# A change to a kernel

A Trainium2 kernel in raw Bass. Each change is traced through the code before it is run; then its result is given, and at the end why.

## The inputs

From the reference program:

~~~python
D_MODEL = 1024
BATCH = 1
SEQ = 256
DEPTH = 2
DEC_BATCH = 8
DEC_SEQ = 1
PAST_LEN = 2048
PAGE_SIZE = 128
N_AB = (DEPTH + 1) // 2
N_C = DEPTH // 2
D_A = D_MODEL // 2
A_GROUPS = 8
CONV_W = 3
HEAD_B = 64
D_B = D_MODEL // 2
H_B = D_B // HEAD_B
R_DECAY = 64
R_AAA = 64
R_GATE = 128
P_B = 3 * D_B + R_DECAY + R_AAA + R_GATE
P_AB = 3 * D_A + P_B
GN_EPS = 64e-5
D_C = D_MODEL
CHUNK = 128
C_GROUPS = 8
C_GROUP_CH = D_C // C_GROUPS
N_EXPERTS = 64
TOP_K = 8
N_GROUPS = 8
TOPK_GROUPS = 4
EXPERTS_PER_GROUP = N_EXPERTS // N_GROUPS
D_EXPERT = 256
D_SHARED = 256
ROUTE_SCALE = 2.5
EPS = 1e-6
kernel_name = 'hybrid_conv_rwkv7_gmlp_moe_adaln_step'
~~~

The reference program's inputs, by name, type and shape:

~~~text
x_prompt: float32 [1, 256, 1024]
x_sample: float32 [8, 1, 1024]
c_prompt: float32 [1, 1024]
c_sample: float32 [8, 1024]
state_conv: float32 [1, 8, 2, 512]
state_shift: float32 [1, 8, 1792]
state_wkv: float32 [1, 8, 8, 64, 64]
w_mod: float32 [2, 1024, 6144]
b_mod: float32 [2, 6144]
norm_g: float32 [2, 4, 1024]
ab_w_in: float32 [1, 1024, 3328]
ab_conv_w: float32 [1, 3, 512]
ab_mu: float32 [1, 1792]
ab_w0: float32 [1, 512]
ab_w_decay_up: float32 [1, 64, 512]
ab_a0: float32 [1, 512]
ab_a_up: float32 [1, 64, 512]
ab_g_up: float32 [1, 128, 512]
ab_k_k: float32 [1, 512]
ab_k_a: float32 [1, 512]
ab_r_k: float32 [1, 8, 64]
ab_gn_g: float32 [1, 512]
ab_gn_b: float32 [1, 512]
ab_w_out: float32 [1, 1024, 1024]
gm_w_in: float32 [1, 1024, 2048]
gm_b_in: float32 [1, 2048]
gm_ln_g: float32 [1, 1024]
gm_ln_b: float32 [1, 1024]
gm_w_s: float32 [1, 8, 128, 128]
gm_b_s: float32 [1, 8, 128]
gm_w_out: float32 [1, 1024, 1024]
moe_w_router: float32 [2, 1024, 64]
moe_b_router: float32 [2, 64]
moe_w_gate: float32 [2, 64, 1024, 256]
moe_w_up: float32 [2, 64, 1024, 256]
moe_w_down: float32 [2, 64, 256, 1024]
moe_ws_gate: float32 [2, 1024, 256]
moe_ws_up: float32 [2, 1024, 256]
moe_ws_down: float32 [2, 256, 1024]
~~~

## The kernel

This version passes the check below. Parts that the changes do not touch are left out, as marked.

~~~python
from contextlib import ExitStack
import numpy as np
import concourse.bass as bass
from concourse import mybir
F32 = mybir.dt.float32
ALU = mybir.AluOpType
ACT = mybir.ActivationFunctionType
AX = mybir.AxisListType
P = 128
D = 1024
DT = D // P
NPR, NSA = 256, 8
T = NPR + NSA
NSEQ = 1 + NSA
DA = DB = 512
H, HD = 8, 64
QT = DB // P
PB = 3 * DB + 256
PBT = PB // P
PROJ = 3 * DA + PB
PROJT = PROJ // P
CH = 64
NCH = NPR // CH
NE, DE = 64, 256
NG, TOPG = 8, 4
TR = T // 3
EPS, GN_EPS = 1e-6, 64e-5
ROUTE_SCALE = 2.5
BIG = 1e30
EMH = float(np.exp(-0.5))
UNIT = 2048
MSLOTS = 5
ESLOTS = 12
ONE = 1
CAP = 64
MAXR = -(-T // CAP)
PROJ_ORDER = [12, 6, 7, 8, 9, 10, 11, 0, 1, 4, 5, 2, 3]
PROJ_TILE = [2 * u + i for u in PROJ_ORDER for i in range(2)]
MOD_PART = 2 * DT
NMOD = 6 * DT
MOD_AT = [8, 11, 15, 18, 21, 24, 27, 30, 33, 36, 39, 42, 45, 48]
NPAIR = NE // 2
EBODY = 4
NTURN = NPAIR // EBODY
PU = 6
RU = NPAIR * PU
SEL_R = NPAIR + 2
HROW = D + NE
NO_ROW = 1000
GAT_R = SEL_R // 2 * 16
XT_R = 2 * (NPAIR + 1)
CB_R = DT * (NPAIR + 1)
C_ID, C_ONE, C_BLK, C_UPS, C_UPI, C_LOS, C_LV0T, C_LV = 0, 128, 256, 384, 512, 640, 768, 896
C_TRI = C_LV + 6 * 128
C_IOTA = C_TRI + 64
C_UPT = C_IOTA + T
C_UPF = C_UPT + P
NCONST = C_UPF + P
V_BMOD, V_NG = 0, 12 * DT
V_VEC = V_NG + 8 * DT
V_GVEC = V_VEC + 54
V_SHIFT = V_GVEC + 40
V_CONV = V_SHIFT + PBT * NSA
V_BROUT = V_CONV + 2 * QT * NSA
V_ROUTER = V_BROUT + 2 * NE
V_LORA = V_ROUTER + 2 * DT * NE
V_GUP = V_LORA + DB
NSMALL = V_GUP + DB
def shape_constants():
    c = np.zeros((P, NCONST), np.float32)
    i = np.arange(P)
    same = (i[:, None] // CH) == (i[None, :] // CH)
    c[:, C_ID:C_ID + P] = np.eye(P)
    c[:, C_ONE:C_ONE + P] = 1.0
    c[:, C_BLK:C_BLK + P] = same
    c[:, C_UPS:C_UPS + P] = same & (i[:, None] < i[None, :])
    c[:, C_UPI:C_UPI + P] = same & (i[:, None] <= i[None, :])
    c[:, C_LOS:C_LOS + P] = same & (i[:, None] > i[None, :])
    for k in range(6):
        b = 1 << k
        m = ((i[:, None] // (2 * b)) == (i[None, :] // (2 * b))) & (i[:, None] // b % 2 == 0) & (i[None, :] // b % 2 == 1)
        c[:, C_LV + k * P:C_LV + (k + 1) * P] = m
        if k == 0:
            c[:, C_LV0T:C_LV0T + P] = m.T
    g = np.arange(8)
    c[:, C_TRI:C_TRI + 64] = (g[None, :] < g[:, None]).reshape(1, 64)
    c[:, C_IOTA:C_IOTA + T] = np.arange(T) - NO_ROW
    c[:, C_UPF:C_UPF + P] = i[:, None] <= i[None, :]
    c[:, C_UPT:C_UPT + P] = i[:, None] < i[None, :]
    return c
def laid_out(w):
    tiles = lambda a, *axes: np.asarray(a).reshape(*axes)
    small = np.zeros((P, NSMALL), np.float32)
    def put(at, a):
        a = a.reshape(P, -1)
        small[:, at:at + a.shape[1]] = a
        return at + a.shape[1]
# ... lines 98 to 117 left out
    made = {
        "small": small,
        "xT": tiles(x, T, P, DT).transpose(1, 2, 0),
        "cT": tiles(c, NSEQ, P, DT).transpose(1, 2, 0),
        "w_mod": tiles(w["w_mod"], 2, P, DT, 3, 2, 4, 32, DT).transpose(0, 3, 2, 1, 5, 4, 7, 6).reshape(NMOD, P, UNIT),
        "ab_w_in": columns(w["ab_w_in"], 256).reshape(-1, P, UNIT),
        "ab_w_out": rows(w["ab_w_out"]).reshape(4, P, UNIT),
# ... lines 125 to 128 left out
def build(nc, ins, outs):
# ... lines 130 to 132 left out
    vec_scratch = nc.dram_tensor("vec_scratch", (NSA, 6, DB), F32).ap()
    out_scratch = nc.dram_tensor("out_scratch", (NSA * H, HD), F32).ap()
    with ExitStack() as ctx:
        def sb(name, shape):
            return ctx.enter_context(nc.sbuf_tensor(name, shape, F32))
        def sem(name):
            return ctx.enter_context(nc.semaphore(name))
# ... lines 140 to 143 left out
        K = sb("K", [P, NCONST])
# ... lines 145 to 148 left out
        psum = ctx.enter_context(nc.psum_tensor("psum", [P, 8, 512], F32))
# ... lines 150 to 165 left out
            def __init__(self, base, size):
                self.base, self.at, self.size = base, 0, size
            def take(self, *shape):
                n = int(np.prod(shape))
                v = self.base[:, self.at:self.at + n]
                self.at += n
                assert self.at <= self.size, self.at
                if len(shape) == 2:
                    v = v.rearrange("p (a b) -> p a b", a=shape[0])
                if len(shape) == 3:
                    v = v.rearrange("p (a b c) -> p a b c", a=shape[0], b=shape[1])
                return v
# ... lines 178 to 189 left out
        PC = side_mem[:, 0:16].rearrange("p (c q) -> p c q", c=NCH)
# ... lines 191 to 205 left out
        XY = flat(26, 34)[:, 0:2048].rearrange("p (m h t) -> p m h t", m=2, h=H)
        X = XY[:, 0]
        Y = (XY[:, 1], flat(52, 56)[:, 0:1024].rearrange("p (h t) -> p h t", h=H))
        Z = flat(34, 38)[:, 0:1024].rearrange("p (h t) -> p h t", h=H)
# ... lines 210 to 221 left out
        ACT_NORMS, DVE_NORMS = (2, 4, 6), (0, 1, 3, 5, 7)
        def squares(k):
            return arena[:, 12 * T:20 * T].rearrange("p (c t) -> p c t", c=DT) if k == 1 else hT
# ... lines 225 to 254 left out
        csum, cmax, cthr = me.take(3), me.take(1), me.take(4)
        ssil, shid = me.take(2, T), me.take(2, T)
        mx = Arena(arena, 17600)
        mx.at = DT * T
        xo = mx.take(3, D)
        S = {}
        def signals(*names):
            for n in names:
                S[n] = sem(n)
        signals("const_in", "const2_in", "c_in", "x_in", "small_in", "small2_in", "swkv_in", "gmisc_in")
        signals("vec", "pool_step", "store", "conv_out", "shift_out")
        signals("c_zero", "c_sb", "mod_mm", "mod_row", "mod_set")
        signals("sq_ready", "sq_act", "ss_mm", "sd_ready", "y_done", "norm_half", "h_ready", "h_act")
        signals("proj_mm", "proj_sb", "mixed", "tail_ready", "tail_tr", "tail_sb", "conv_done", "zeros")
        signals("lora_in", "lora_mm", "lora_sb", "cs_ready", "exp_step", "exp_ready", "kksq_ready", "kkss_mm", "kknorm",
                "rk_ready", "rk_mm", "pad_ready", "ops_ready", "tok_tr", "tok_sb")
        signals("gram_mm", "gram_sb", "xy0", "z_mm", "z_sb", "d_mm", "xy", "rhs_mm", "rhs_sb", "u_mm", "u_sb",
                "o_mm", "o_sb", "s_mm", "s_sb", "wkv_tr", "wkv_sb", "rwkv_free")
        signals("svec_tr", "svec_sb", "svec_out", "svec_in", "samp_out", "samp_in", "samp_tr", "samp_sb")
        signals("gn_mm", "gn_c", "gn_sd", "yab_ready", "out_mm", "out_sb")
        signals("z_mm1", "z_sb1", "vmu_mm", "vc_ready", "vvar_mm", "ln_sd", "v_ready", "ws_tr", "ws_sb", "vt_tr", "vt_sb",
                "vs_sb", "vs_stored", "sg_mm", "sg_ready")
        signals("logit_mm", "score_ready", "mask_ready", "rank_mm", "htr_mm", "htr_sb", "htok_out",
                "sh_mm", "sh_act", "sh_hid", "shd_mm", "shd_sb", "fin_tr", "fin_sb")
        signals("round_set", "sel", "slot_tr", "selT_sb", "idx", "gather_go", "comb_ready", "gat_a", "gat_b", "xt_mm", "xt_sb", "wt_set", "gsil", "ghid",
                "ht_mm", "ht_sb", "os_a", "os_b", "cb_mm", "cb_add", "unit_used", "idxf", "next")
        mload = [sem(f"mload{i}") for i in range(MSLOTS)]
        eload = [sem(f"eload{i}") for i in range(ESLOTS)]
        h_rows = [nc.dram_tensor(f"h_rows{l}", (T, HROW), F32).ap() for l in range(2)]
        nrounds = ctx.enter_context(nc.sbuf_tensor("nrounds", [P, 2], mybir.dt.int32))
        rounds = sb("rounds", [P, 2])
        slot_idx = ctx.enter_context(nc.sbuf_tensor("slot_idx", [P, 4], mybir.dt.uint32))
        so_tok = s_tmp[0:NSA].rearrange("p i j -> p (i j)")[:, 0:DB]
        def back_bank(c):
            return 5 + (c + 1) % 3
        def gram_bank(g):
            return g % 4 if g < 4 or 10 <= g < 14 else 4 + g % 2 if g < 10 else 4 + g % 4
        svec_tok = [(v, n, b.rearrange("p (v n) -> p v n", v=n)) for v, n, b in (
            (0, 2, tmp[0:NSA].rearrange("p a t -> p (a t)")[:, 0:2 * DB]),
            (2, 2, outT[0:NSA].rearrange("p a t -> p (a t)")[:, 0:2 * DB]),
            (4, 1, Uz[0:NSA, 0]), (5, 1, rhs_s[0:NSA]))]
        mix_units, mod_unit, proj_unit = [], [], []
        def mod_loads(a, b):
            for u in range(a, b):
                mod_unit.append(len(mix_units))
                mix_units.append(("mod", w_mod[u], 4))
        mod_loads(0, MOD_AT[0])
        for u in range(PROJT // 2):
            proj_unit.append(len(mix_units))
            mix_units.append(("proj", ab_w_in[PROJ_ORDER[u]], DT))
            mod_loads(MOD_AT[u], MOD_AT[u + 1])
        U_ABO = len(mix_units)
        for u in range(4):
            mix_units.append(("abo", ab_w_out[u], 2))
        def shared_units(l):
            mix_units.append(("shg", moe_ws_gate[l].rearrange("(p c) f -> p (c f)", c=DT), DT))
            mix_units.append(("shu", moe_ws_up[l].rearrange("(p c) f -> p (c f)", c=DT), DT))
            mix_units.append(("shd", moe_ws_down[l].rearrange("(p j) n -> p (j n)", j=2), 2))
        shared_units(0)
        N0 = len(mix_units)
        for u in (4, 5, 6, 7, 0, 1, 2, 3):
            mix_units.append(("gmi", gm_w_in[u], DT))
        for u in range(4):
            mix_units.append(("gmo", gm_w_out[u], 2))
        shared_units(1)
        N1 = len(mix_units)
        U_GMI, U_GMO = N0, N0 + 8
        U_SH = (N0 - 3, N1 - 3)
        def mix_view(n):
            return ring[:, n % MSLOTS, :].rearrange("p (a n) -> p a n", a=mix_units[n][2])
        def eslot(j):
            return (j + PU) % ESLOTS
        block = ctx.enter_context(nc.Block())
        @block.sync
        def _(sp):
            def load(dst, src, s):
                sp.dma_start(dst, src).then_inc(S[s], 16)
            load(cin, c_T, "c_in")
            load(xT[:, :, :], x_T, "x_in")
            load(K[:, 0:C_BLK], constants[:, 0:C_BLK], "const_in")
            def wait_used(n):
                kind, l = mix_units[n][0], int(n >= N0)
                if kind == "mod":
                    sp.wait_ge(S["mod_mm"], mod_unit.index(n) + 1)
                elif kind == "proj":
                    sp.wait_ge(S["proj_mm"], 2 * (proj_unit.index(n) + 1))
                elif kind == "gmi":
                    sp.wait_ge(S["z_mm1"], 2 * (n - U_GMI + 1))
                elif kind in ("abo", "gmo"):
                    sp.wait_ge(S["out_mm"], 8 * (l + 1))
                elif kind in ("shg", "shu"):
                    sp.wait_ge(S["sh_mm"], 2 * l + (1 if kind == "shg" else 2))
                else:
                    sp.wait_ge(S["shd_mm"], 8 * (l + 1))
            def mix_load(n):
                if n >= MSLOTS:
                    wait_used(n - MSLOTS)
                sp.dma_start(ring[:, n % MSLOTS, :], mix_units[n][1]).then_inc(mload[n % MSLOTS], 16)
            for n in range(MSLOTS):
                mix_load(n)
            load(small[:, 0:V_ROUTER], small_v[:, 0:V_ROUTER], "small_in")
            for n in range(MSLOTS, 16):
                mix_load(n)
# ... lines 358 to 364 left out
            def expert_load(l, pair2, j):
                sp.dma_start(ring[:, eslot(j), :], expert_src(l, pair2 + (j // PU * 2 + j % 2), j % PU // 2)).then_inc(eload[eslot(j)], 16)
# ... lines 367 to 384 left out
            def expert_src(l, e, kind):
                w = (moe_w_gate, moe_w_up, moe_w_down)[kind]
                src = w[l, e] if isinstance(e, int) else w[l, bass.ds(e, 1)].rearrange("o a b -> (o a) b")
                return src.rearrange("(p c) n -> p (c n)", p=P)
            def free_slots(l):
                for j in range(PU):
                    expert_load(l, 0, j)
                expert_load(l, 0, PU + MSLOTS)
# ... lines 393 to 406 left out
            def load(dst, src, s):
                pool.dma_start(dst, src).then_inc(S[s], 16)
# ... lines 409 to 437 left out
            def step(i):
                n[0] += 1
                i.then_inc(S["pool_step"], 1)
                pool.wait_ge(S["pool_step"], n[0])
# ... lines 442 to 445 left out
            def row_sums(out):
                for n in (32, 16, 8, 4, 2):
                    step(nc.gpsimd.tensor_tensor(t[:, :, 0:n], t[:, :, 0:n], t[:, :, n:2 * n], ALU.add))
                step(nc.gpsimd.tensor_tensor(out, t[:, :, 0], t[:, :, 1], ALU.add))
# ... lines 450 to 482 left out
                def gather(jj, count):
                    pool.wait_ge(S["idx"], count)
                    pool.sem_inc(S["gather_go"], 1)
                    pool.indirect_dma_start(xg[jj % 2], None, h_rows[l], bass.IndirectOffsetOnAxis(slot_idx[:, jj:jj + 1], 0),
                                            bounds_check=T - 1, oob_is_err=False).then_inc(S["gat_" + "ab"[jj % 2]], 16)
                def first_pairs(r):
                    for j in range(2):
                        if not isinstance(r, int):
                            pool.wait_ge(S["xt_mm"], r * XT_R)
                        gather(j, r * SEL_R + (j + 1))
# ... lines 493 to 518 left out
        def _(pe):
            def mm(out, lhsT, rhs, start=True, stop=True):
                return nc.tensor.matmul(out, lhsT, rhs, start=start, stop=stop)
            def tr(out, in_):
                return nc.tensor.transpose(out, in_, ident[0:in_.shape[0], 0:in_.shape[0]])
            def arrived(n):
                pe.wait_ge(mload[n % MSLOTS], 16 * (n // MSLOTS + 1))
            def sum_squares(k):
                for c in range(DT):
                    if k in ACT_NORMS:
                        pe.wait_ge(S["sq_act"], DT * ACT_NORMS.index(k) + c + 1)
                    else:
                        pe.wait_ge(S["sq_ready"], DT * DVE_NORMS.index(k) + c + 1)
                    last = mm(psum[:, 7, 0:T], ones, squares(k)[:, c, :], c == 0, c == DT - 1)
                last.then_inc(S["ss_mm"], 1)
            def mod_units(a, b):
                for u in range(a, b):
                    g, c = u // DT, u % DT
                    arrived(mod_unit[u])
                    if c == 0 and g >= 2:
                        pe.wait_ge(S["mod_row"], g - 1)
                    w = mix_view(mod_unit[u])
                    for j in range(4):
                        last = mm(psum[32 * j:32 * j + 32, 6 + g % 2, :], cT[:, c, :], w[:, j, :], c == 0, c == DT - 1)
                    last.then_inc(S["mod_mm"], 1)
            pe.wait_ge(S["c_sb"], 1)
            mod_units(0, 2)
            pe.wait_ge(S["const_in"], 16)
            sum_squares(0)
            mod_units(2, MOD_AT[0])
            pe.wait_ge(S["sd_ready"], 1)
            pe.wait_ge(S["h_ready"], 1)
# ... lines 551 to 555 left out
                        last = tr(psum[0:NSEQ, 2 + q // 4, (q % 4) * P:(q % 4 + 1) * P], pb[:, q, NPR - 1:T])
                    last.then_inc(S["tail_tr"], 1)
                elif pos == 16:
                    pe.wait_ge(S["small2_in"], 16)
                    pe.wait_ge(S["lora_in"], 2)
                    pe.wait_ge(S["tail_sb"], 1)
                    for q in range(QT):
                        last = mm(psum[:, 2 + q, 0:T], lora[0:64, q * P:(q + 1) * P], xm[0:64, 12, :])
                    last.then_inc(S["lora_mm"], 1)
                elif pos == 17:
                    pe.wait_ge(S["lora_sb"], 1)
                    for q in range(QT):
                        last = mm(psum[:, 2 + q, 0:T], lora[64:128, q * P:(q + 1) * P], xm[64:128, 12, :])
                    last.then_inc(S["lora_mm"], 1)
                elif pos == 18:
                    pe.wait_ge(S["lora_sb"], 2)
                    for q in range(QT):
                        last = mm(psum[:, 2 + q, 0:T], gup[:, q * P:(q + 1) * P], xm[:, 13, :])
                    last.then_inc(S["lora_mm"], 1)
                elif pos == 20:
                    pe.wait_ge(S["lora_sb"], 3)
                    pe.wait_ge(S["kksq_ready"], 1)
                    for q in range(QT):
                        last = mm(psum[:, 2 + q, 0:T], blk, tmp[:, q, :])
                    last.then_inc(S["kkss_mm"], 1)
                elif pos == 22:
                    pe.wait_ge(S["kknorm"], 1)
                    pe.wait_ge(S["rk_ready"], 1)
                    for q in range(QT):
                        last = mm(psum[:, 2 + q, 0:T], blk, bonus[:, q, :])
                    last.then_inc(S["rk_mm"], 1)
            for pos in range(PROJT):
                m, n = PROJ_TILE[pos], proj_unit[pos // 2]
                if pos % 2 == 0:
                    arrived(n)
                if pos >= 2:
                    pe.wait_ge(S["proj_sb"], pos - 1)
                w = mix_view(n)
                for c in range(DT):
                    last = mm(psum[:, pos % 2, 0:T], w[:, c, (m % 2) * P:(m % 2 + 1) * P], hT[:, c, :], c == 0, c == DT - 1)
                last.then_inc(S["proj_mm"], 1)
                if pos % 2:
                    mod_units(MOD_AT[pos // 2], MOD_AT[pos // 2 + 1])
                beside_projection(pos)
            pe.wait_ge(S["proj_sb"], PROJT)
            pe.wait_ge(S["pad_ready"], 1)
            pe.wait_ge(S["exp_ready"], 1)
            for v, src in enumerate((r_, cs, kh, v_, kk, bb)):
                for q in range(QT):
                    last = tr(psum[0:NSA, v, q * P:(q + 1) * P], src[:, q, NPR:T])
            last.then_inc(S["svec_tr"], 1)
            pe.wait_ge(S["mod_row"], 5)
            pe.wait_ge(S["tail_ready"], 1)
            for q in range(QT):
                last = tr(psum[0:10, 6, q * P:(q + 1) * P], conv_in[:, 8 + q, NPR - 2:T])
            last.then_inc(S["tail_tr"], 1)
            pe.wait_ge(S["svec_sb"], 1)
            pe.wait_ge(S["pad_ready"], 2)
            for t in range(2):
                for v, src in enumerate((v_, bb, kh)):
                    for q in range(QT):
                        last = tr(psum[:, 3 * t + v, q * P:(q + 1) * P], src[:, q, t * P:(t + 1) * P])
            last.then_inc(S["tok_tr"], 1)
            pe.wait_ge(S["tail_sb"], 2)
            pe.wait_ge(S["ops_ready"], 1)
            pe.wait_ge(S["tok_sb"], 2)
            pairs = ((Az, bb), (bb, Az), (kh, Az), (bb, Rz), (kh, Rz))
            def side(a, h, t):
                return a[:, h if a.shape[1] == H else h // 2, t * P:(t + 1) * P]
            def gram_products(t, m):
                for hh in range(2):
                    g = t * 10 + m * 2 + hh
                    if 6 <= g < 10:
                        pe.wait_ge(S["gram_sb"], g - 1)
                    elif g >= 18:
                        pe.wait_ge(S["gram_sb"], g - 3)
                    for h in range(4 * hh, 4 * hh + 4):
                        last = mm(psum[:, gram_bank(g), (h % 4) * P:(h % 4 + 1) * P], side(pairs[m][0], h, t), side(pairs[m][1], h, t))
                    last.then_inc(S["gram_mm"], 1)
            def level_z(t, k):
                for hh in range(2):
                    n = t * 10 + (k - 1) * 2 + hh
                    if n >= 2:
                        pe.wait_ge(S["xy"], n - 1)
                    for h in range(4 * hh, 4 * hh + 4):
                        last = mm(psum[:, 2 * hh, (h % 4) * P:(h % 4 + 1) * P], L1[:, h, :], Y[t][:, h, :])
                    last.then_inc(S["z_mm"], 1)
            def level_d(t, k):
                for hh in range(2):
                    pe.wait_ge(S["z_sb"], t * 10 + (k - 1) * 2 + hh + 1)
                    for h in range(4 * hh, 4 * hh + 4):
                        last = mm(psum[:, 2 * hh, (h % 4) * P:(h % 4 + 1) * P], X[:, h, :], Z[:, h, :])
                    for h in range(4 * hh, 4 * hh + 4):
                        if k == 5:
                            break
                        last = mm(psum[:, 2 * hh + 1, (h % 4) * P:(h % 4 + 1) * P], Z[:, h, :], X[:, h, :])
                    last.then_inc(S["d_mm"], 1)
            def chunk_rhs(c):
                t, p0, par = c // 2, 64 * (c % 2), c % 2
                if c >= 1:
                    pe.wait_ge(S["s_sb"], c)
                for h in range(H):
                    o = psum[p0:p0 + 64, 6, h * 64:(h + 1) * 64]
                    if c >= 1:
                        mm(o, Az[:, h, c * CH:(c + 1) * CH], S0T[:, h // 2, :], True, False)
                    last = mm(o, L2T[:, h, p0:p0 + 64], Vz[:, par, t, h * 64:(h + 1) * 64], c == 0, True)
                last.then_inc(S["rhs_mm"], 1)
            def chunk_u(c):
                pe.wait_ge(S["rhs_sb"], c + 1)
                p0 = 64 * (c % 2)
                for h in range(H):
                    last = mm(psum[p0:p0 + 64, 7, h * 64:(h + 1) * 64], Y[c // 2][:, h, p0:p0 + 64], rhs_s[:, h * 64:(h + 1) * 64])
                last.then_inc(S["u_mm"], 1)
            def chunk_out(c):
                pe.wait_ge(S["u_sb"], c + 1)
                t, p0, par = c // 2, 64 * (c % 2), c % 2
                for h in range(H):
                    ps = slice(64 * (h % 2), 64 * (h % 2) + 64)
                    o = psum[ps, 4, (h // 2) * 64:(h // 2 + 1) * 64]
                    if c >= 1:
                        mm(o, S0T[:, h // 2, :], Rz[:, h, c * CH:(c + 1) * CH], True, False)
                    mm(o, Uz[:, par, h * 64:(h + 1) * 64], R1T[:, h, p0:p0 + 64], c == 0, False)
                    last = mm(o, Vz[:, par, t, h * 64:(h + 1) * 64], R2T[:, h, p0:p0 + 64], False, True)
                last.then_inc(S["o_mm"], 1)
                for h in range(H):
                    ps = slice(64 * (h % 2), 64 * (h % 2) + 64)
                    o = psum[ps, 5, (h // 2) * 64:(h // 2 + 1) * 64]
                    mm(o, Btok[:, t, h * 64:(h + 1) * 64], Uz[:, par, h * 64:(h + 1) * 64], True, False)
                    last = mm(o, Ktok[:, t, h * 64:(h + 1) * 64], Vz[:, par, t, h * 64:(h + 1) * 64], False, True)
                last.then_inc(S["s_mm"], 1)
            pe.wait_ge(S["zeros"], 6)
            gram_products(0, 0)
            gram_products(0, 1)
            pe.wait_ge(S["xy0"], 2)
            for k in range(1, 6):
                level_z(0, k)
                if k <= 3:
                    gram_products(0, k + 1)
                level_d(0, k)
            pe.wait_ge(S["xy"], 10)
            gram_products(1, 0)
            gram_products(1, 1)
            pe.wait_ge(S["xy0"], 4)
            pe.wait_ge(S["gram_sb"], 10)
            level_z(1, 1)
            chunk_rhs(0)
            level_d(1, 1)
            pe.wait_ge(S["mod_row"], 6)
            chunk_u(0)
            level_z(1, 2)
            chunk_out(0)
            level_d(1, 2)
            chunk_rhs(1)
            level_z(1, 3)
            chunk_u(1)
            level_d(1, 3)
            chunk_out(1)
            level_z(1, 4)
            pe.wait_ge(S["s_sb"], 2)
            gram_products(1, 2)
            level_d(1, 4)
            gram_products(1, 3)
            level_z(1, 5)
            gram_products(1, 4)
            level_d(1, 5)
            pe.wait_ge(S["gram_sb"], 20)
            pe.wait_ge(S["xy"], 20)
            for c in (2, 3):
                chunk_rhs(c)
                chunk_u(c)
                chunk_out(c)
            pe.wait_ge(S["s_sb"], NCH)
            for q in range(QT):
                last = tr(psum[0:64, 0, q * P:(q + 1) * P], S0T[:, q, :])
            last.then_inc(S["wkv_tr"], 1)
            pe.wait_ge(S["samp_in"], 16)
            for q in range(QT):
                last = tr(psum[:, 1, q * NSA:(q + 1) * NSA], so_tok[:, q * P:(q + 1) * P])
            last.then_inc(S["samp_tr"], 1)
            pe.wait_ge(S["wkv_sb"], 1)
            pe.wait_ge(S["samp_sb"], 1)
            for q in range(QT):
                last = mm(psum[:, q, 0:T], blk, outT[:, q, :])
            last.then_inc(S["gn_mm"], 1)
            arrived(U_ABO)
            arrived(U_ABO + 1)
            def mixer_a_part(tiles):
                for m in tiles:
                    for q in range(QT):
                        mm(psum[:, 4 + m, 0:T], mix_view(U_ABO + q // 2)[:, q % 2, m * P:(m + 1) * P], y_a[:, q, :], q == 0, False)
            mixer_a_part((0, 1))
            pe.wait_ge(S["gn_c"], 1)
            for q in range(QT):
                last = mm(psum[:, q, 0:T], blk, tmp[:, q, :])
# ... lines 750 to 754 left out
                def add(m, sources):
                    for q in sources:
                        if l == 1 and m == 0:
                            pe.wait_ge(S["sg_ready"], q + 1)
                        last = mm(psum[:, (m + 4) % 8, 0:T], mix_view(u0 + q // 2)[:, q % 2, m * P:(m + 1) * P], rhs[:, q, :], q == 0, q == 7)
                    return last
# ... lines 761 to 781 left out
                def shared_in(b, n):
                    arrived(n)
                    for j in range(2):
                        for c in range(DT):
                            last = mm(psum[:, b + j, 0:T], mix_view(n)[:, c, j::2], hT[:, c, :], c == 0, c == DT - 1)
                    last.then_inc(S["sh_mm"], 1)
# ... lines 788 to 801 left out
                def slots():
                    for t in range(3):
                        last = tr(psum[:, 4, t * TR:(t + 1) * TR], slotsel[0:TR, t].rearrange("p a s -> p (a s)"))
                    last.then_inc(S["slot_tr"], 1)
                def first_slots(r, j):
                    pe.wait_ge(S["sel"], r * SEL_R + (j + 1))
                    if j:
                        pe.wait_ge(S["selT_sb"], r * SEL_R + j)
                    slots()
# ... lines 811 to 824 left out
                def rows_in(x, back_done):
                    for half in range(2):
                        if half:
                            pe.wait_ge(S["cb_add"], back_done)
                        for c in range(4 * half, 4 * half + 4):
                            last = tr(psum[:, 4 + half, (c % 4) * P:(c % 4 + 1) * P], x[:, c * P:(c + 1) * P])
                        last.then_inc(S["xt_mm"], 1)
# ... lines 832 to 840 left out
                            def arrived_units(kind):
                                for e in range(2):
                                    pe.wait_ge(eload[s0 + 2 * kind + e], r * (RU // ESLOTS * 16) + i * 32 + 16 * (b // 2 + 1))
                            def product(kind):
                                arrived_units(kind)
                                for c in range(DT):
                                    for e in range(2):
                                        x = mm(psum[64 * e:64 * e + 64, kind, 0:DE], xgT[:, c, 64 * e:64 * e + 64],
                                               ring[:, s0 + 2 * kind + e, c * DE:(c + 1) * DE], c == 0, c == DT - 1)
                                        if c == DT - 1:
                                            x.then_inc(S["unit_used"], 1)
# ... lines 852 to 957 left out
            def f(out, in_, func, **kw):
                return nc.scalar.activation(out, in_, func, **kw)
            def root(k):
                act.wait_ge(S["ss_mm"], k + 1)
                f(rstd[:, :], psum[:, 7, 0:T], ACT.Sqrt, bias=eps[:, 0:1]).then_inc(S["sd_ready"], 1)
            def pre(k):
                for c in range(DT):
                    act.wait_ge(S["y_done"], DT * (k // 2 - 1) + c + 1)
                    f(hT[:, c, :], xT[:, c, :], ACT.Square, scale=D ** -0.5).then_inc(S["sq_act"], 1)
                root(k)
                sh, sc = mod[:, k // 4, 3 * (k // 2 % 2)], mod[:, k // 4, 3 * (k // 2 % 2) + 1]
                act.wait_ge(S["norm_half"], k // 2)
                for c in range(4):
                    last = f(hT[:, c, 0:NPR], hT[:, c, 0:NPR], ACT.Identity, bias=sh[:, c, 0:1], scale=sc[:, c, 0:1])
                last.then_inc(S["h_act"], 1)
# ... lines 973 to 1023 left out
            def outputs(l, y):
                for m in range(DT):
                    act.wait_ge(S["out_mm"], 8 * l + m + 1)
                    f(y[:, m, :], psum[:, (m + 4) % 8, 0:T], ACT.Copy).then_inc(S["out_sb"], 1)
# ... lines 1028 to 1043 left out
                def slot_tokens(jj):
                    f(selT[jj], psum[:, 4, 0:T], ACT.Copy).then_inc(S["selT_sb"], 1)
# ... lines 1046 to 1053 left out
                def rows_in(base):
                    for half in range(2):
                        act.wait_ge(S["xt_mm"], base + (half + 1))
                        f(xgT[:, half * 4:half * 4 + 4, :], psum[:, 4 + half, :].rearrange("p (c s) -> p c s", c=4), ACT.Copy).then_inc(S["xt_sb"], 1)
# ... lines 1058 to 1111 left out
        def _(dve):
            V = nc.vector
            done = [0]
            def v(i):
                done[0] += 1
                i.then_inc(S["vec"], 1)
                dve.wait_ge(S["vec"], done[0])
            def over(col, n):
                return col.unsqueeze(len(col.shape)).broadcast_to([*col.shape, n])
            def inverse_root(k):
                dve.wait_ge(S["ss_mm"], k + 1)
                dve.wait_ge(S["sd_ready"], k + 1)
                v(V.reciprocal(rstd[:, :], rstd[:, :]))
            def rms(k, src, tile_ready=None):
                for c in range(DT):
                    if tile_ready:
                        dve.wait_ge(S[tile_ready[0]], tile_ready[1] + c + 1)
                    V.scalar_tensor_tensor(squares(k)[:, c, :], src[:, c, :], 1.0 / D, src[:, c, :], ALU.mult, ALU.mult).then_inc(S["sq_ready"], 1)
                inverse_root(k)
            wide = lambda n=DT: rstd[:, :].unsqueeze(1).broadcast_to([P, n, T])
            def shift_samples(l, half):
                sh, sc = mod[:, l, 3 * half], mod[:, l, 3 * half + 1]
                v(V.tensor_tensor(hT[:, :, NPR:T], hT[:, :, NPR:T], sc[:, :, 1:NSEQ], ALU.mult))
                V.tensor_tensor(hT[:, :, NPR:T], hT[:, :, NPR:T], sh[:, :, 1:NSEQ], ALU.add)
            def shift_prompt(l, half, tiles):
                sh, sc = mod[:, l, 3 * half], mod[:, l, 3 * half + 1]
                for c in tiles:
                    last = V.tensor_scalar(hT[:, c, 0:NPR], hT[:, c, 0:NPR], sc[:, c, 0:1], sh[:, c, 0:1], ALU.mult, ALU.add)
                last.then_inc(S["h_ready"], 1)
            def pre(k, l, half):
                inverse_root(k)
                V.tensor_tensor(hT[:, 0:4, :], xT[:, 0:4, :], wide(4), ALU.mult).then_inc(S["norm_half"], 1)
                v(V.tensor_tensor(hT[:, 4:8, :], xT[:, 4:8, :], wide(4), ALU.mult))
                dve.wait_ge(S["norm_half"], k // 2)
                shift_samples(l, half)
                shift_prompt(l, half, range(4, DT))
            def post(k, l, half, y, tile_ready=None):
                rms(k, y, tile_ready)
                v(V.tensor_tensor(y, y, wide(), ALU.mult))
                g = mod[:, l, 3 * half + 2]
                v(V.tensor_tensor(y[:, :, NPR:T], y[:, :, NPR:T], g[:, :, 1:NSEQ], ALU.mult))
                V.tensor_tensor(xT[:, :, NPR:T], xT[:, :, NPR:T], y[:, :, NPR:T], ALU.add)
                for c in range(DT):
                    V.scalar_tensor_tensor(xT[:, c, 0:NPR], y[:, c, 0:NPR], g[:, c, 0:1], xT[:, c, 0:NPR], ALU.mult, ALU.add).then_inc(S["y_done"], 1)
                dve.wait_ge(S["y_done"], DT * (2 * l + half + 1))
            V.memset(eps[:, 0:1], EPS)
            V.memset(eps[:, 1:2], GN_EPS)
            V.memset(cT, 0.0).then_inc(S["c_zero"], 1)
            dve.wait_ge(S["c_zero"], 1)
            dve.wait_ge(S["x_in"], 16)
            rms(0, xT[:, :, :])
            v(V.tensor_tensor(hT[:, :, :], xT[:, :, :], wide(), ALU.mult))
            def mod_group(g):
                l = g // 3
                dve.wait_ge(S["mod_mm"], DT * (g + 1))
                V.transpose(modT.rearrange("p a c s -> p (a c s)"), psum[:, 6 + g % 2, :]).then_inc(S["mod_row"], 1)
                dve.wait_ge(S["mod_row"], g + 1)
                for a in range(2):
                    part = g % 3 * 2 + a
                    m, new, bias = mod[:, l, part], modT[:, a, :, 0:NSEQ], over(b_modT[:, l, part], NSEQ)
                    if part % 3 == 0:
                        last = V.tensor_tensor(m, new, bias, ALU.add)
                    else:
                        v(V.scalar_tensor_tensor(m, new, 2.0 - part % 3, bias, ALU.add, ALU.add))
                        last = V.tensor_tensor(m, m, over(ngT[:, l, part // 3 * 2 + part % 3 - 1], NSEQ), ALU.mult)
                    last.then_inc(S["mod_set"], 1)
                dve.wait_ge(S["mod_set"], 2 * (g + 1))
            dve.wait_ge(S["small_in"], 16)
            mod_group(0)
            shift_samples(0, 0)
            shift_prompt(0, 0, range(DT))
            mod_group(1)
            mod_group(2)
            dve.wait_ge(S["const2_in"], 16)
            dve.wait_ge(S["proj_sb"], PBT)
            V.tensor_tensor(xm[:, :, 1:NPR], pb[:, :, 0:NPR - 1], pb[:, :, 1:NPR], ALU.subtract)
            V.tensor_scalar(xm[:, :, 0:1], pb[:, :, 0:1], -1.0, None, ALU.mult)
            v(V.tensor_tensor(xm[:, :, NPR:T], st_shift, pb[:, :, NPR:T], ALU.subtract))
            for q in reversed(range(PBT)):
                last = V.scalar_tensor_tensor(xm[:, q, :], xm[:, q, :], mu[:, q:q + 1], pb[:, q, :], ALU.mult, ALU.add)
            last.then_inc(S["mixed"], 1)
            dve.wait_ge(S["mixed"], 1)
            dve.wait_ge(S["tail_tr"], 1)
            V.tensor_copy(sh_out, psum[0:NSEQ, 2:6, :].rearrange("p a b -> p (a b)")[:, 0:PB]).then_inc(S["tail_sb"], 1)
            V.memset(Uz, 0.0)
            V.memset(rhs_s, 0.0)
            mod_group(3)
            dve.wait_ge(S["lora_sb"], 1)
            v(V.tensor_scalar(ld, ld, -EMH, None, ALU.mult))
            for q in range(QT):
                for c in range(NCH):
                    s = slice(c * CH, (c + 1) * CH)
                    V.tensor_tensor_scan(cs[:, q, s], ones[:, 0:CH], ld[:, q, s], 0.0, ALU.mult, ALU.add)
            v(V.tensor_copy(cs[:, :, NPR:T], ld[:, :, NPR:T]))
            V.tensor_tensor(px, cs, ld, ALU.subtract).then_inc(S["cs_ready"], 1)
            v(V.tensor_tensor(kk, k_, over(k_k, T), ALU.mult))
            V.tensor_tensor(tmp, kk, kk, ALU.mult).then_inc(S["kksq_ready"], 1)
            dve.wait_ge(S["lora_sb"], 2)
            v(V.tensor_scalar(kh, a_sig, -1.0, None, ALU.add))
            v(V.tensor_tensor(kh, kh, over(k_a, T), ALU.mult))
            v(V.scalar_tensor_tensor(kh, kh, 1.0, k_, ALU.add, ALU.mult))
            v(V.tensor_tensor(bonus, r_, over(r_k, T), ALU.mult))
            V.tensor_tensor(bonus, bonus, kh, ALU.mult).then_inc(S["rk_ready"], 1)
            mod_group(4)
            dve.wait_ge(S["kknorm"], 1)
            v(V.tensor_scalar(tmp, tmp, 1e-12, None, ALU.max))
            v(V.reciprocal(tmp, tmp))
            v(V.tensor_tensor(kk, kk, tmp, ALU.mult))
            v(V.tensor_tensor(bb, kk, a_sig, ALU.mult))
            dve.wait_ge(S["rk_mm"], 1)
            V.tensor_tensor(bonus, psum[:, 2:6, 0:T], v_, ALU.mult).then_inc(S["pad_ready"], 1)
            dve.wait_ge(S["pad_ready"], 1)
            dve.wait_ge(S["proj_sb"], PROJT - 4)
            gated = conv_in[:, 8:12, :]
            V.tensor_tensor(gated, gated, conv_in[:, 0:4, :], ALU.mult).then_inc(S["tail_ready"], 1)
            dve.wait_ge(S["tail_ready"], 1)
            for q in range(QT):
                y, gq = conv_t[:, q, :], gated[:, q, :]
                wq = [conv_w[:, w, q:q + 1] for w in range(3)]
                v(V.tensor_scalar(y, gq, wq[2], None, ALU.mult))
                v(V.scalar_tensor_tensor(y[:, 1:NPR], gq[:, 0:NPR - 1], wq[1], y[:, 1:NPR], ALU.mult, ALU.add))
                v(V.scalar_tensor_tensor(y[:, 2:NPR], gq[:, 0:NPR - 2], wq[0], y[:, 2:NPR], ALU.mult, ALU.add))
                v(V.scalar_tensor_tensor(y[:, NPR:T], st_conv[:, 1, q], wq[1], y[:, NPR:T], ALU.mult, ALU.add))
                v(V.scalar_tensor_tensor(y[:, NPR:T], st_conv[:, 0, q], wq[0], y[:, NPR:T], ALU.mult, ALU.add))
            dve.wait_ge(S["proj_sb"], PROJT)
            V.tensor_tensor(y_a, conv_t, conv_in[:, 4:8, :], ALU.mult).then_inc(S["conv_done"], 1)
            dve.wait_ge(S["conv_done"], 1)
            mod_group(5)
            dve.wait_ge(S["exp_ready"], 1)
            pr = slice(0, NPR)
            dve.wait_ge(S["svec_tr"], 1)
            V.tensor_tensor(bb[:, :, pr], bb[:, :, pr], ld[:, :, pr], ALU.mult)
            V.tensor_tensor(kh[:, :, pr], kh[:, :, pr], ld[:, :, pr], ALU.mult).then_inc(S["pad_ready"], 1)
            dve.wait_ge(S["tail_tr"], 2)
            V.tensor_copy(cv_out, psum[0:10, 6, :]).then_inc(S["tail_sb"], 1)
            for o in range(2):
                own = slice(64 * o, 64 * o + 64)
                V.tensor_tensor(Az[own, o::2, :], px[own, :, pr], kk[own, :, pr], ALU.mult)
                V.tensor_tensor(Rz[own, o::2, :], cs[own, :, pr], r_[own, :, pr], ALU.mult)
            for c in range(NCH):
                last = V.tensor_copy(PC[:, c, :], cs[:, :, c * CH + CH - 1])
            last.then_inc(S["ops_ready"], 1)
            dve.wait_ge(S["ops_ready"], 1)
            dve.wait_ge(S["shift_out"], 32)
            dve.wait_ge(S["tok_tr"], 1)
            for t in range(2):
                V.tensor_copy(Vz[0:64, 0, t, :], psum[0:64, 3 * t, :])
                last = V.tensor_copy(Vz[64:128, 1, t, :], psum[64:128, 3 * t, :])
            last.then_inc(S["tok_sb"], 1)
            def wide4(col):
                return K[:, col:col + P].unsqueeze(1).broadcast_to([P, 4, P])
            quad = lambda b: psum[:, b, :].rearrange("p (h t) -> p h t", h=4)
            gram = ((L1, C_LOS), None, (L2T, C_UPS), (R1T, C_UPI), (R2T, C_UPI))
            def gram_masks(t, m):
                dst, mask_ = gram[m]
                for hh in range(2):
                    g = t * 10 + m * 2 + hh
                    dve.wait_ge(S["gram_mm"], g + 1)
                    V.tensor_tensor(dst[:, 4 * hh:4 * hh + 4, :], quad(gram_bank(g)), wide4(mask_), ALU.mult).then_inc(S["gram_sb"], 1)
            def start_inverse(t):
                for hh in range(2):
                    hs = slice(4 * hh, 4 * hh + 4)
                    g = t * 10 + 2 + hh
                    dve.wait_ge(S["gram_mm"], g + 1)
                    V.tensor_tensor(Y[t][:, hs], quad(gram_bank(g)), wide4(C_LV), ALU.mult).then_inc(S["gram_sb"], 1)
                wide8 = lambda col: K[:, col:col + P].unsqueeze(1).broadcast_to([P, H, P])
                dve.wait_ge(S["gram_sb"], t * 10 + 4)
                v(V.tensor_tensor(X, L1, wide8(C_LV0T), ALU.mult))
                V.tensor_tensor(X, wide8(C_ID), X, ALU.subtract)
                for hh in range(2):
                    hs = slice(4 * hh, 4 * hh + 4)
                    V.tensor_tensor(Y[t][:, hs], wide4(C_ID), Y[t][:, hs], ALU.subtract).then_inc(S["xy0"], 1)
                dve.wait_ge(S["xy0"], 2 * t + 2)
            def level_z(t, k):
                for hh in range(2):
                    hs = slice(4 * hh, 4 * hh + 4)
                    dve.wait_ge(S["z_mm"], t * 10 + (k - 1) * 2 + hh + 1)
                    V.tensor_tensor(Z[:, hs], quad(2 * hh), wide4(C_LV + k * P), ALU.mult).then_inc(S["z_sb"], 1)
            def level_xy(t, k):
                for hh in range(2):
                    hs = slice(4 * hh, 4 * hh + 4)
                    n = t * 10 + (k - 1) * 2 + hh
                    dve.wait_ge(S["d_mm"], n + 1)
                    last = V.tensor_tensor(Y[t][:, hs], Y[t][:, hs], quad(2 * hh), ALU.subtract)
                    if k < 5:
                        last = V.tensor_tensor(X[:, hs], X[:, hs], quad(2 * hh + 1), ALU.subtract)
                    last.then_inc(S["xy"], 1)
                    dve.wait_ge(S["xy"], n + 1)
            def chunk_rhs(c):
                ps = slice(64 * (c % 2), 64 * (c % 2) + 64)
                dve.wait_ge(S["rhs_mm"], c + 1)
                V.tensor_copy(rhs_s[ps, :], psum[ps, 6, :]).then_inc(S["rhs_sb"], 1)
            def chunk_u(c):
                ps = slice(64 * (c % 2), 64 * (c % 2) + 64)
                dve.wait_ge(S["u_mm"], c + 1)
                V.tensor_scalar(Uz[ps, c % 2, :], psum[ps, 7, :], -1.0, None, ALU.mult).then_inc(S["u_sb"], 1)
            def chunk_out(c):
                dve.wait_ge(S["o_mm"], c + 1)
                V.tensor_copy(outT[:, :, c * CH:(c + 1) * CH], psum[:, 4, 0:256].rearrange("p (q t) -> p q t", q=QT)).then_inc(S["o_sb"], 1)
                dve.wait_ge(S["s_mm"], c + 1)
                s_ps = psum[:, 5, 0:256].rearrange("p (q i) -> p q i", q=QT)
                if c == 0:
                    v(V.tensor_copy(S0T, s_ps))
                else:
                    v(V.tensor_tensor(S0T, S0T, s_ps, ALU.add))
                V.tensor_tensor(S0T, S0T, over(PC[:, c, :], HD), ALU.mult).then_inc(S["s_sb"], 1)
                dve.wait_ge(S["s_sb"], c + 1)
            dve.wait_ge(S["svec_out"], 64)
            gram_masks(0, 0)
            start_inverse(0)
            for k in range(1, 6):
                level_z(0, k)
                if k <= 3:
                    gram_masks(0, k + 1)
                level_xy(0, k)
            gram_masks(1, 0)
            start_inverse(1)
            level_z(1, 1)
            chunk_rhs(0)
            level_xy(1, 1)
            chunk_u(0)
            level_z(1, 2)
            chunk_out(0)
            level_xy(1, 2)
            chunk_rhs(1)
            level_z(1, 3)
            chunk_u(1)
            level_xy(1, 3)
            chunk_out(1)
            level_z(1, 4)
            gram_masks(1, 2)
            level_xy(1, 4)
            gram_masks(1, 3)
            level_z(1, 5)
            gram_masks(1, 4)
            level_xy(1, 5)
            for c in (2, 3):
                chunk_rhs(c)
                chunk_u(c)
                if c == 2:
                    for q in range(QT):
                        last = V.scalar_tensor_tensor(bonus[:, q], bonus[:, q], gn_b[:, q:q + 1], g_t[:, q], ALU.add, ALU.mult)
                    v(last)
                    v(V.tensor_tensor(g_t, g_t, over(gn_g, T), ALU.mult))
                chunk_out(c)
            dve.wait_ge(S["samp_tr"], 1)
            V.tensor_copy(outT[:, :, NPR:T], psum[:, 1, 0:QT * NSA].rearrange("p (q s) -> p q s", q=QT)).then_inc(S["samp_sb"], 1)
            dve.wait_ge(S["samp_sb"], 1)
            dve.wait_ge(S["o_sb"], NCH)
            dve.wait_ge(S["gn_mm"], 1)
            v(V.scalar_tensor_tensor(outT, psum[:, 0:4, 0:T], -1.0 / HD, outT, ALU.mult, ALU.add))
            V.scalar_tensor_tensor(tmp, outT, 1.0 / HD, outT, ALU.mult, ALU.mult).then_inc(S["gn_c"], 1)
            v(V.tensor_tensor(outT, outT, g_t, ALU.mult))
            dve.wait_ge(S["gn_mm"], 2)
            dve.wait_ge(S["gn_sd"], 1)
            for q in (slice(0, 2), slice(2, 4)):
                v(V.reciprocal(tmp[:, q], tmp[:, q]))
                v(V.tensor_tensor(outT[:, q], outT[:, q], tmp[:, q], ALU.mult))
                V.tensor_tensor(outT[:, q], outT[:, q], bonus[:, q], ALU.add).then_inc(S["yab_ready"], 1)
            def moe(l):
                if l == 0:
                    dve.wait_ge(S["rwkv_free"], 1)
                g3 = lambda a: a[0:TR]
                dve.wait_ge(S["score_ready"], l + 1)
                v(V.tensor_tensor(g3(sel), g3(score), brout[:, l].unsqueeze(1).broadcast_to([TR, 3, NE]), ALU.add))
                for t in range(3):
                    for g in range(NG):
                        last = V.max(out=gt8[0:TR, t, g, :], in_=sel[0:TR, t, g * 8:(g + 1) * 8])
                v(last)
# ... lines 1381 to 1423 left out
                def choose(j2):
                    iota = K[0:TR, C_IOTA:C_IOTA + CAP].unsqueeze(1).unsqueeze(1).broadcast_to([TR, 3, 2, CAP])
                    p = posm[0:TR, :, bass.ds(j2, 2)] if not isinstance(j2, int) else posm[0:TR, :, j2:j2 + 2]
                    V.tensor_tensor(slotsel[0:TR], iota, over(p, CAP), ALU.is_equal).then_inc(S["sel"], 1)
                def take_slots(jj, count):
                    dve.wait_ge(S["selT_sb"], count)
                    V.tensor_tensor_reduce(sel_tok, selT[jj], K[:, C_IOTA:C_IOTA + T], 1.0, float(NO_ROW),
                                           ALU.mult, ALU.add, idxf[:, jj:jj + 1]).then_inc(S["idxf"], 1)
                    dve.wait_ge(S["idxf"], count)
                    V.tensor_copy(slot_idx[:, jj:jj + 1], idxf[:, jj:jj + 1]).then_inc(S["idx"], 1)
                def take_weights(b, j2, count):
                    dve.wait_ge(S["xt_mm"], count)
                    V.tensor_copy(wt[0:64, b:b + 1], xg[b % 2][0:64, bass.ds(j2 + D, 1)])
                    V.tensor_copy(wt[64:128, b:b + 1], xg[b % 2][64:128, bass.ds(j2 + (D + 1), 1)]).then_inc(S["wt_set"], 1)
                def add_back(base, tiles=range(DT)):
                    for c in tiles:
                        dve.wait_ge(S["cb_mm"], base + (c + 1))
                        V.tensor_tensor(yacc[:, c, :], yacc[:, c, :], psum[:, back_bank(c), 0:T], ALU.add).then_inc(S["cb_add"], 1)
# ... lines 1442 to 1514 left out
_INS = ['state_conv', 'state_wkv', 'gm_w_s', 'gm_b_s', 'moe_w_gate', 'moe_w_up', 'moe_w_down', 'moe_ws_gate', 'moe_ws_up', 'moe_ws_down']
_OUTS = [(1, NPR, D), (NSA, 1, D), (1, 1, 2, DA), (1, NSA, 2, DA), (1, 1, PB), (1, NSA, PB), (1, 1, H, HD, HD), (1, NSA, H, HD, HD), (1, NSA, 1, D)]
def kernel(**inputs):
# ... lines 1518 to 1523 left out
    for name, a in given.items():
        arrays[f"in_{name}"] = a
        ins.append(nc.dram_tensor(f"in_{name}", a.shape, F32, kind="ExternalInput").ap())
    arrays["shape_constants"] = shape_constants()
    ins.append(nc.dram_tensor("shape_constants", (P, NCONST), F32, kind="ExternalInput").ap())
    for i, shape in enumerate(_OUTS):
        outs.append(nc.dram_tensor(f"out_{i}_dram", shape, F32, kind="ExternalOutput").ap())
# ... lines 1531 to 1534 left out
~~~

## The check

Each version is built for the chip and then run in the instruction-level simulator with its race detector on. The run must end, and the outputs must be finite and agree with the reference within bounds. A version can fail by a data race, a semaphore race, a deadlock, NaN or inf, wrong values, a read of memory that it has not written, or a refusal by the build. The simulator fills memory that was never written with NaN and refuses most reads of bytes that still belong to an earlier tile. The race detector takes semaphore waits and drains, with what follows from them, as order. Queue order serves between TensorE's matmuls and transposes, except in the row-tile case below; on another engine it does not order a compute instruction's write after an earlier compute instruction's read, whatever the distance. It also counts as data races, when nothing orders them, two engines on one PSUM bank and 32-partition quadrant, reads included; two matmuls from different row tiles of one tiling mode into one bank and quadrant; and two Pool instructions in which different Q7 cores both read or both write the same 16 partitions, the cores being counted from each operand's start partition. A wait on an engine's compute instruction covers its earlier compute instructions. Most reads of SBUF or PSUM bytes last written under another tensor's name are refused, padding included.

## Change 1, to the kernel above

~~~diff
--- before.py
+++ after.py
@@ -38,7 +38,7 @@
 PROJ_TILE = [2 * u + i for u in PROJ_ORDER for i in range(2)]
 MOD_PART = 2 * DT
 NMOD = 6 * DT
-MOD_AT = [8, 11, 15, 18, 21, 24, 27, 30, 33, 36, 39, 42, 45, 48]
+MOD_AT = [8, 9, 10, 11, 13, 14, 15, 17, 18, 19, 21, 22, 23, 24]
 NPAIR = NE // 2
 EBODY = 4
 NTURN = NPAIR // EBODY
@@ -303,6 +303,7 @@
             proj_unit.append(len(mix_units))
             mix_units.append(("proj", ab_w_in[PROJ_ORDER[u]], DT))
             mod_loads(MOD_AT[u], MOD_AT[u + 1])
+        mod_loads(MOD_AT[-1], NMOD)
         U_ABO = len(mix_units)
         for u in range(4):
             mix_units.append(("abo", ab_w_out[u], 2))
@@ -604,11 +605,12 @@
                 for q in range(QT):
                     last = tr(psum[0:NSA, v, q * P:(q + 1) * P], src[:, q, NPR:T])
             last.then_inc(S["svec_tr"], 1)
-            pe.wait_ge(S["mod_row"], 5)
+            pe.wait_ge(S["mod_row"], 3)
             pe.wait_ge(S["tail_ready"], 1)
             for q in range(QT):
                 last = tr(psum[0:10, 6, q * P:(q + 1) * P], conv_in[:, 8 + q, NPR - 2:T])
             last.then_inc(S["tail_tr"], 1)
+            mod_units(24, 30)
             pe.wait_ge(S["svec_sb"], 1)
             pe.wait_ge(S["pad_ready"], 2)
             for t in range(2):
@@ -617,6 +619,7 @@
                         last = tr(psum[:, 3 * t + v, q * P:(q + 1) * P], src[:, q, t * P:(t + 1) * P])
             last.then_inc(S["tok_tr"], 1)
             pe.wait_ge(S["tail_sb"], 2)
+            mod_units(30, 34)
             pe.wait_ge(S["ops_ready"], 1)
             pe.wait_ge(S["tok_sb"], 2)
             pairs = ((Az, bb), (bb, Az), (kh, Az), (bb, Rz), (kh, Rz))
@@ -686,15 +689,18 @@
             pe.wait_ge(S["zeros"], 6)
             gram_products(0, 0)
             gram_products(0, 1)
+            mod_units(34, 36)
             pe.wait_ge(S["xy0"], 2)
             for k in range(1, 6):
                 level_z(0, k)
                 if k <= 3:
                     gram_products(0, k + 1)
+                mod_units(34 + 2 * k, 36 + 2 * k)
                 level_d(0, k)
             pe.wait_ge(S["xy"], 10)
             gram_products(1, 0)
             gram_products(1, 1)
+            mod_units(46, 48)
             pe.wait_ge(S["xy0"], 4)
             pe.wait_ge(S["gram_sb"], 10)
             level_z(1, 1)
@@ -1195,7 +1201,6 @@
             V.tensor_copy(sh_out, psum[0:NSEQ, 2:6, :].rearrange("p a b -> p (a b)")[:, 0:PB]).then_inc(S["tail_sb"], 1)
             V.memset(Uz, 0.0)
             V.memset(rhs_s, 0.0)
-            mod_group(3)
             dve.wait_ge(S["lora_sb"], 1)
             v(V.tensor_scalar(ld, ld, -EMH, None, ALU.mult))
             for q in range(QT):
@@ -1212,7 +1217,6 @@
             v(V.scalar_tensor_tensor(kh, kh, 1.0, k_, ALU.add, ALU.mult))
             v(V.tensor_tensor(bonus, r_, over(r_k, T), ALU.mult))
             V.tensor_tensor(bonus, bonus, kh, ALU.mult).then_inc(S["rk_ready"], 1)
-            mod_group(4)
             dve.wait_ge(S["kknorm"], 1)
             v(V.tensor_scalar(tmp, tmp, 1e-12, None, ALU.max))
             v(V.reciprocal(tmp, tmp))
@@ -1236,7 +1240,6 @@
             dve.wait_ge(S["proj_sb"], PROJT)
             V.tensor_tensor(y_a, conv_t, conv_in[:, 4:8, :], ALU.mult).then_inc(S["conv_done"], 1)
             dve.wait_ge(S["conv_done"], 1)
-            mod_group(5)
             dve.wait_ge(S["exp_ready"], 1)
             pr = slice(0, NPR)
             dve.wait_ge(S["svec_tr"], 1)
@@ -1258,6 +1261,7 @@
                 V.tensor_copy(Vz[0:64, 0, t, :], psum[0:64, 3 * t, :])
                 last = V.tensor_copy(Vz[64:128, 1, t, :], psum[64:128, 3 * t, :])
             last.then_inc(S["tok_sb"], 1)
+            mod_group(3)
             def wide4(col):
                 return K[:, col:col + P].unsqueeze(1).broadcast_to([P, 4, P])
             quad = lambda b: psum[:, b, :].rearrange("p (h t) -> p h t", h=4)
@@ -1324,8 +1328,11 @@
                 if k <= 3:
                     gram_masks(0, k + 1)
                 level_xy(0, k)
+                if k == 3:
+                    mod_group(4)
             gram_masks(1, 0)
             start_inverse(1)
+            mod_group(5)
             level_z(1, 1)
             chunk_rhs(0)
             level_xy(1, 1)
~~~

### Trace

**Step 1, the hunks in order.**
- `MOD_AT` now reads 8, 9, 10, 11, 13, 14, 15, 17, 18, 19, 21, 22, 23, 24. It sets how many mod units follow each projection pair, in load order and in PE order.
- `mod_loads(MOD_AT[-1], NMOD)` appends units 24 to 47 to `mix_units` before `U_ABO`.
- PE after `svec_tr`: the `mod_row` wait drops from 5 to 3, then `mod_units(24, 30)` follows the tail transposes into bank 6.
- PE: `mod_units(30, 34)` follows the `tail_sb` 2 wait.
- PE: `mod_units(34, 36)` comes before the `xy0` 2 wait, `mod_units(34 + 2 * k, 36 + 2 * k)` goes inside each level, and `mod_units(46, 48)` comes before the `xy0` 4 wait.
- DVE: `mod_group(3)`, `(4)` and `(5)` leave their old places. They return after `tok_sb`, after `level_xy(0, 3)` and after `start_inverse(1)`. `mod_group(0)`, `(1)` and `(2)` stay.

**Step 2, unit coverage and load order.** The table has 14 entries and the loop has `PROJT // 2` = 13 turns, since PROJT = 12 + 14 = 26. The last turn loads `mod_loads(23, 24)`, then 24 to 48 is appended. On PE the calls cover 0–2, 2–8, 8–24, 24–30, 30–34, 34–36, 36–46 in five pairs, and 46–48. Every unit is consumed once and in ascending order. The ring order (proj u, then its mod units) is also PE's order, so `wait_used` with `mod_mm` ≥ u + 1 matches. Nothing is wrong with the ring indexing. The rest of the SP queue is partly left out.

**Step 3, banks for the moved groups.** Group g uses bank `6 + g % 2`.
- Group 3 uses bank 7. Unit 24 waits `mod_row` ≥ 2, so DVE has read group 1 out of bank 7.
- Group 4 uses bank 6. Unit 32 waits `mod_row` ≥ 3 and comes after `tail_sb` ≥ 2, which DVE raises on the copy out of `psum[0:10, 6, :]`. That closes the overlap with the tail transposes.
- Group 5 uses bank 7. Unit 40 waits `mod_row` ≥ 4, the read of group 3.

The tok transposes use banks 0 to 5. Gram products 0 to 9 use banks 0 to 5, and 10 to 13 use banks 2, 3, 0 and 1. None of these touch 6 or 7.

**Step 4, bank 6 against `chunk_rhs(0)`.** Could PE overwrite group 4 in bank 6 before DVE transposes it? DVE runs `mod_group(4)` after `level_xy(0, 3)`, and PE passes `pe.wait_ge(S["xy"], 10)` first. The tenth `xy` comes from a later DVE instruction, which covers the earlier read. `chunk_u(0)` in bank 7 sits behind `mod_row` ≥ 6. Both are ordered.

**Step 5, progress of the late groups.** `mod_group(3)` needs `mod_mm` 32. PE supplies it in `mod_units(30, 34)`, before waiting for `tok_sb` 2. `mod_group(4)` needs 40, and turn k = 2 supplies units 38 and 39. `mod_group(5)` needs 48, supplied by `mod_units(46, 48)`, which waits on nothing that follows `mod_group(5)`. The three moved groups do not block in themselves.

**Step 6, the groups that were not moved.** Does the thinner `MOD_AT` still feed `mod_group(2)` in time? It waits `dve.wait_ge(S["mod_mm"], DT * (g + 1))`, which is 24. PE runs `mod_units(MOD_AT[pos // 2], MOD_AT[pos // 2 + 1])` at odd `pos`:
- pos 1: unit 8, so `mod_mm` = 9.
- pos 13: `MOD_AT[6]` = 15 to 17, so `mod_mm` = 17. `mod_group(1)`, which needs 16, passes here.
- pos 15: `MOD_AT[7]` = 17 to 18, so `mod_mm` = 18.
- pos 25: `MOD_AT[12]` = 23 to 24, so `mod_mm` = 24.

`mod_group(2)` can therefore pass only after PE has finished pos 25.

**Step 7, what PE needs before pos 25.** At pos 16 `beside_projection` executes `pe.wait_ge(S["small2_in"], 16)`, `pe.wait_ge(S["lora_in"], 2)` and `pe.wait_ge(S["tail_sb"], 1)`. The printed increments of `tail_sb` are both on DVE: the `sh_out` copy and, much later, the `cv_out` copy. The `sh_out` copy stands after these lines in DVE order:

`mod_group(1)`, `mod_group(2)`, `dve.wait_ge(S["const2_in"], 16)`, `dve.wait_ge(S["proj_sb"], PBT)`, the `mixed` work, `dve.wait_ge(S["tail_tr"], 1)`.

DVE stands in `mod_group(2)` with `mod_mm` = 18. PE stands at pos 16 with `tail_sb` = 0 and cannot reach units 18 to 23. Each waits for the other.

**Step 8, testing whether an unseen line could release it.** ScalarE code around the LoRA and projection work is left out, and it could in principle raise `tail_sb`. Even then, pos 20 waits `pe.wait_ge(S["kksq_ready"], 1)`, printed on DVE as the `tmp = kk * kk` product, again after `mod_group(2)`. Pos 22 waits `rk_ready`, also from a later DVE instruction. By pos 19 `mod_mm` is `MOD_AT[10]` = 21, and at pos 20 it is unchanged, short of 24. The cycle thus appears at more than one place.

**Step 9, the same count under the old table.** Old `MOD_AT[6]` was 24, so `mod_mm` reached 24 at pos 11 and 30 by pos 15. DVE left `mod_group(2)` well before PE's pos 16. The old groups 3 and 4 needed 32 and 40. These came at pos 17 (33) and pos 23 (42), after the waits at pos 16 and pos 22 whose producers stood ahead of those groups. The new table removes that margin for group 2 alone, because its DVE call stayed put.

**Step 10, weighing.** The cycle depends on program order and semaphore counts, so it is met on every schedule. Steps 3 and 4 show no bank conflict that would come earlier. Loads proceed only until ring slots fill, so SP then waits too. The forecast is a deadlock: PE at pos 16 on `tail_sb` (at the latest pos 20 on `kksq_ready`), DVE in `mod_group(2)` on `mod_mm` ≥ 24.

Verdict before the run: it deadlocks (chance of passing: 2 in 100).

### Result

The version deadlocked.

~~~text
DeadlockException: Deadlock detected!
simulate(): machine quiescent with 22 timeline(s) still parked — deadlock:
  core 0 I-117: parked on SemWait { wait: SyncWait { sync_type: semaphore, id: 126, ant_name: Some("proj_mm"), wait_mode: sem_ge_imm, wait_value: Some(18), wait_reg: None }, receive_overhead_ns: 0 }
  core 0 I-1402: parked on SemWait { wait: SyncWait { sync_type: semaphore, id: 134, ant_name: Some("lora_in"), wait_mode: sem_ge_imm, wait_value: Some(2), wait_reg: None }, receive_overhead_ns: 12 }
  core 0 I-4345: parked on SemWait { wait: SyncWait { sync_type: semaphore, id: 128, ant_name: Some("mixed"), wait_mode: sem_ge_imm, wait_value: Some(1), wait_reg: None }, receive_overhead_ns: 8 }
[cut]
~~~

## Trying a fix

Steps 6 and 7 found it: PE parks at pos 16, on `lora_in` ≥ 2 just before `tail_sb`; `mixed` ≥ 1 needs DVE past `mod_group(2)`, and SP's `proj_mm` ≥ 18 needs pos 17. The list is cut. Moving group 2 behind the projection keeps the thinner table.

~~~diff
--- before.py
+++ after.py
@@ -1188,5 +1188,4 @@
             shift_prompt(0, 0, range(DT))
             mod_group(1)
-            mod_group(2)
             dve.wait_ge(S["const2_in"], 16)
             dve.wait_ge(S["proj_sb"], PBT)
@@ -1241,4 +1240,5 @@
             V.tensor_tensor(y_a, conv_t, conv_in[:, 4:8, :], ALU.mult).then_inc(S["conv_done"], 1)
             dve.wait_ge(S["conv_done"], 1)
+            mod_group(2)
             dve.wait_ge(S["exp_ready"], 1)
             pr = slice(0, NPR)
~~~

After `conv_done`, count 24 comes from pos 25, which no longer needs anything behind `mod_group(2)`. PE's `mod_row` ≥ 3 still guards bank 6, and units 24 to 31 need only `mod_row` ≥ 2. The main risk is hidden: left-out stores on SP may stand behind loads that now wait for late mod units, while DVE waits for `shift_out` or `svec_out`. The buffer of `modT` may also be shared late. Chance of passing: 66 in 100.

The patched version passed the check.

The pass confirms that PE reaches count 24 once the mixing no longer stands behind `mod_group(2)`; the left-out SP and `modT` lines, at which the forecast guessed, did no harm (not run on a chip). This cures the fault and keeps the thinner table; it gives up the early read of group 2. For bank 7, units 24 to 31 need only `mod_row` ≥ 2; in PE's stream they also stand behind `pe.wait_ge(S["mod_row"], 3)`, which the new place of `mod_group(2)` satisfies before DVE waits for `svec_tr`.

## Why change 1 failed

The rule comes from the code: in-order streams and semaphore counts. A wait that stands ahead of a producer must not depend on work behind a consumer of that producer's full count. Before the change, the old table brought `mod_mm` to 24 at pos 9, ahead of every wait that PE makes from pos 16 on. A chip would hang too (not run); the Trainium skill's page "Debugging Trainium Hangs" names unsatisfiable semaphore waits as a cause.

The trace in hindsight. Steps 6 and 7 decided it. Step 9 miscounts the old table. "Old `MOD_AT[6]` was 24": it was 27, and `mod_mm` was 27 at pos 11. "30 by pos 15": it was 33. "pos 17 (33)": 33 came at pos 15, before the wait at pos 16. "pos 23 (42)": 42 came at pos 21, before pos 22. Step 10, "PE at pos 16 on `tail_sb`", is wrong: PE is parked on the `lora_in` wait in front of it. The lines that raise `lora_in` are left out, so that they stand behind `mixed` is inferred; the printed lines close the cycle at the `tail_sb` wait in any case. Step 8 rightly noted that ScalarE's lines are left out, and closed the doubt with `kksq_ready`. The pass of the patched version settles that the three moved groups in steps 3 to 5 do not block.

To carry over. When producer work is spread later along one engine's stream, recompute the cumulative count at each of that engine's waits. Compare it with every consumer threshold standing ahead of the instructions that satisfy those waits, above all for consumers the edit left in place.
